# A change to a kernel

A Trainium2 kernel in Tile for eight cores. Each change is traced through the code before it is run; then its result is given, and at the end why.

## The inputs

From the reference program:

~~~python
D_MODEL = 1024
BATCH = 1
SEQ = 512
DEPTH = 1
HG_HEADS = 4
HG_KDIM = 128
HG_VDIM = 128
HG_WIDTH = HG_HEADS * HG_KDIM
HG_CHUNK = 64
ATT_GROUPS = ((128, 1), (512, 4), (2048, 16))
ATT_HEADS_PER_GROUP = 4
ATT_HEAD_DIM = 128
N_ATT_HEADS = ATT_HEADS_PER_GROUP * len(ATT_GROUPS)
ATT_QKV_WIDTH = N_ATT_HEADS * ATT_HEAD_DIM
ATT_WIDTH = ATT_HEADS_PER_GROUP * ATT_HEAD_DIM
ATT_BLOCK = 128
ALIBI_MAX = 8.0
COL_WIDTHS = (HG_WIDTH, HG_WIDTH, HG_HEADS * HG_VDIM, HG_HEADS * HG_VDIM,
              ATT_QKV_WIDTH, ATT_QKV_WIDTH, ATT_QKV_WIDTH, D_MODEL, D_MODEL)
IN_COLS = sum(COL_WIDTHS)
D_FF = 2816
CONV_W = 3
N_MOD = 6
EPS = 1e-6
kernel_name = "hybrid_hgrn2_dilated_attn_convffn_adaln"
_drawn_inputs = setup_float32
def setup_float32(seed: int = 0) -> dict:
    key = jax.random.key(0)
    ks = jax.random.split(key, 18)
    nrm = jax.random.normal
    f32 = jnp.float32
    D = D_MODEL
    return {
        "x": nrm(ks[0], (BATCH, SEQ, D), f32),
        "c": nrm(ks[1], (BATCH, D), f32),
        "w_ada": nrm(ks[2], (DEPTH, D, N_MOD * D), f32) * (0.5 * D ** -0.5),
        "b_ada": nrm(ks[3], (DEPTH, N_MOD * D), f32) * 0.01,
        "g_norm_mix": 1.0 + 0.02 * nrm(ks[4], (DEPTH, D), f32),
        "w_in": nrm(ks[5], (DEPTH, D, IN_COLS), f32) * D ** -0.5,
        "lb_logits": 0.1 * nrm(ks[6], (DEPTH + 1, HG_WIDTH), f32),
        "g_hg_norm": 1.0 + 0.02 * nrm(ks[7], (DEPTH, HG_HEADS, HG_VDIM), f32),
        "w_branch_a": nrm(ks[8], (DEPTH, HG_HEADS * HG_VDIM, D), f32) * (HG_HEADS * HG_VDIM) ** -0.5,
        "w_branch_b": nrm(ks[9], (DEPTH, ATT_WIDTH, D), f32) * ATT_WIDTH ** -0.5,
        "w_out": nrm(ks[10], (DEPTH, D, D), f32) * D ** -0.5,
        "g_norm_ffn": 1.0 + 0.02 * nrm(ks[11], (DEPTH, D), f32),
        "w_up": nrm(ks[12], (DEPTH, D, 2 * D_FF), f32) * D ** -0.5,
        "conv_w": nrm(ks[13], (DEPTH, CONV_W, D_FF), f32) * CONV_W ** -0.5,
        "conv_b": 0.01 * nrm(ks[14], (DEPTH, D_FF), f32),
        "w_down": nrm(ks[15], (DEPTH, D_FF, D), f32) * D_FF ** -0.5,
        "g_final": 1.0 + 0.02 * nrm(ks[16], (D,), f32),
    }
def setup_float32(seed=0):
    import zlib
    import numpy as np
    out = dict(_drawn_inputs(seed))
    spreads = {}
    factors = {'b_ada': 3.143,
     'g_norm_mix': 4.412,
     'lb_logits': 8.0,
     'g_hg_norm': 7.074,
     'g_norm_ffn': 13.767,
     'conv_b': 39.059,
     'g_final': 8.287}
    for name, (base, spread) in spreads.items():
        noise = np.random.default_rng([zlib.crc32(name.encode()), seed]).standard_normal(out[name].shape)
        drawn = base * np.exp(spread * noise) if base else spread * noise
        out[name] = __import__('jax').numpy.asarray(drawn.astype(out[name].dtype))
    for name, factor in factors.items():
        out[name] = (out[name] * factor).astype(out[name].dtype)
    return out
def setup_inputs():
    return {k: jnp.asarray(v).astype(jnp.bfloat16) for k, v in setup_float32(0).items()}
~~~

## The kernel

This version passes the check below. Parts that the changes do not touch are left out, as marked.

~~~python
import contextlib
import numpy as np
import ml_dtypes
from concourse import mybir
import concourse.bass as bass
BF = mybir.dt.bfloat16
F32 = mybir.dt.float32
AF = mybir.ActivationFunctionType
OP = mybir.AluOpType
ENG = mybir.EngineType
G8 = [list(range(8))]
EPS = 1e-6
NEG = -1e30
def input_shard_spec():
    e = ("core_a", "core_b", "hbm")
    return {"conv_w": (None, None, e), "conv_b": (None, e)}
def hgrn_consts():
    t = np.arange(128)
    T = np.zeros((8, 128, 128), np.float32)
    T[0] = (t[:, None] <= t[None, :])
    for li, n in enumerate((64, 32, 16, 8, 4)):
        for c in range(128):
# ... lines 23 to 36 left out
    M = np.zeros((3, 128, 128), np.float32)
# ... lines 38 to 41 left out
    ident = np.eye(128, dtype=np.float32)
    allc = np.concatenate([T, M], 0).transpose(1, 0, 2).reshape(128, 11 * 128)
    return np.concatenate([ident, -ident, allc], 1).astype(ml_dtypes.bfloat16)
def attn_bias():
# ... lines 46 to 48 left out
    for j in range(4):
# ... lines 50 to 55 left out
        for i, b in enumerate((prev, cur, g1, g2)):
            out[j, :, i, :] = b
            out[j, :, 4 + i, :] = b.T
    return out.reshape(4, 128, 1024).astype(np.float32)
def arm_tables():
    out = np.zeros((8, 128, 2048), ml_dtypes.bfloat16)
    h = hgrn_consts()[:, 256:]
    bias = attn_bias()
    for r in range(8):
        if r % 2 == 0:
            out[r, :, 0:11 * 128] = h
        else:
            out[r] = np.ascontiguousarray(bias[r // 2]).view(ml_dtypes.bfloat16)
    return out.reshape(1024, 2048)
MAN = {ENG.SP, ENG.PE, ENG.Activation, ENG.DVE}
def kernel(tc, ins, outs):
    es = contextlib.ExitStack()
    with es:
        es.enter_context(tc.manual_schedule(engines=MAN))
        body(tc, ins, outs, es)
def body(tc, ins, outs, es):
    nc = tc.nc
    V, A, P, T, S = nc.vector, nc.scalar, nc.gpsimd, nc.tensor, nc.sync
# ... lines 79 to 82 left out
    def after(inst, target):
        t = getattr(target, "ins", target)
        tc.add_manual_dep(inst.ins, t.name, sync_dep)
    w_in = ins["w_in"][0].rearrange("(k p) c -> p k c", p=128)
    w_ada = ins["w_ada"][0].rearrange("(k p) c -> p k c", p=128)
    pool = es.enter_context(tc.sbuf_pool(name="main", bufs=1))
    mid_es = contextlib.ExitStack()
    mid = mid_es.enter_context(tc.sbuf_pool(name="mid", bufs=1))
    def tl(shape, dt, name):
        return pool.tile(shape, dt, name=name)
    def ml(shape, dt, name):
        return mid.tile(shape, dt, name=name)
    def rows(name):
        h = ins[name]
        ap = h[:] if len(h.shape) == 1 else h[:, :].flatten() if len(h.shape) == 2 else h[:, :, :].flatten()
        return ap.rearrange("(a b) -> a b", b=128)
    pk1 = tl([76, 128], BF, "pk1")
    S.dma_start(out=pk1[0:8, :], in_=rows("c"))
    idn = tl([128, 256], BF, "idn")
    A.dma_start(out=idn[:], in_=idn_d[:, :])
    ident, nident = idn[:, 0:128], idn[:, 128:256]
    xf = [ml([128, 1024], BF, f"xf{i}") for i in range(4)]
    for i in range(3):
        A.dma_start(out=xf[i][:], in_=ins["x"][0][i * 128:(i + 1) * 128, :])
    ones = tl([128, 128], BF, "ones")
    V.memset(ones[:], 1.0)
    epsb = tl([128, 1], F32, "epsb")
    V.memset(epsb[:], EPS)
    wrm = tl([128, 512], BF, "wrm")
    V.memset(wrm[:], 0.0)
    LNEXP = "natural_log_exp_and_others"
    A.preload_act_table_set("sigmoid_and_others")
    pid = nc.partition_id()
    odd = pid % 2
    pj = pid // 2
    tc.mark_branch_hint_location("arm", hint=1 - odd)
    wada1 = ml([128, 8, 256], BF, "wada1")
    S.dma_start(out=wada1[:], in_=w_ada[:, :, bass.ds(pid * 256, 256)])
    S.dma_start(out=xf[3][:], in_=ins["x"][0][384:512, :])
    S.dma_start(out=pk1[8:16, :], in_=rows("g_norm_mix"))
    S.dma_start(out=pk1[16:64, :], in_=rows("b_ada"))
    S.dma_start(out=pk1[64:72, :], in_=rows("lb_logits"))
    S.dma_start(out=pk1[72:76, :], in_=rows("g_hg_norm"))
    mh = tl([128, 4], F32, "mh")
    P.memset(mh[:], -0.5)
    gs = tl([128, 8, 4, 64], BF, "gs")
    P.memset(gs[:].rearrange("p a b c -> p (a b c)"), 0.0)
    pk2 = tl([28, 128], BF, "pk2")
    P.memset(pk2[:], 0.0)
    yb = tl([128, 8, 64], BF, "yb")
    v1 = tl([128, 76], F32, "v1")
    m1all = tl([128, 8, 2], F32, "m1all")
    Am = tl([128, 8], F32, "Am")
    Bm = tl([128, 8], F32, "Bm")
    hT = ml([128, 8, 512], BF, "hT")
    scb = tl([128, 8], BF, "scb")
    def lnexp(out, src, n):
        A.activation(out, src, AF.Ln, bias=epsb[0:out.shape[0], :], scale=1.0 / n)
        A.activation(out, out, AF.Exp, scale=-0.5)
    def warm(ps, n):
        for _ in range(n):
            T.matmul(ps[:], lhsT=ones[:], rhs=wrm[:], start=True, stop=True)
    with tc.sbuf_pool(name="ph0", bufs=1) as p0, tc.psum_pool(name="ps0", bufs=1) as q0:
        junk = q0.tile([128, 512], F32, name="junk")
        tpc = q0.tile([128, 8], BF, name="tpc")
        mps = q0.tile([128, 2], F32, name="mps")
        tp1 = q0.tile([128, 76], BF, name="tp1")
        tpx = [q0.tile([128, 2, 512], BF, name=f"tpx{k}") for k in range(4)]
        warm(junk, 8)
        sgc = p0.tile([8, 128], F32, name="sgc")
        A.activation(sgc[:], pk1[0:8, :], AF.Sigmoid)
        cs = p0.tile([8, 128], BF, name="cs")
        V.tensor_tensor(out=cs[:], in0=pk1[0:8, :], in1=sgc[:], op=OP.mult)
        T.transpose(tpc[:], cs[:], ident[0:8, 0:8])
        warm(junk, 4)
        m1 = p0.tile([128, 2], F32, name="m1")
        ssa = p0.tile([128, 8], F32, name="ssa")
        rrt = p0.tile([128, 4], F32, name="rrt")
        m1c = None
        def stats(i):
            sq = p0.tile([128, 1024], BF, name=f"sq{i}")
            A.activation(sq[:, 0:576], xf[i][:, 0:576], AF.Square, accum_out=ssa[:, 2 * i:2 * i + 1])
            V.tensor_tensor_reduce(out=sq[:, 576:1024], in0=xf[i][:, 576:1024], in1=xf[i][:, 576:1024], scale=1.0,
                                   scalar=1024 * EPS, op0=OP.mult, op1=OP.add, accum_out=ssa[:, 2 * i + 1:2 * i + 2])
        def rstd(i):
            V.tensor_tensor(out=rrt[:, i:i + 1], in0=ssa[:, 2 * i:2 * i + 1], in1=ssa[:, 2 * i + 1:2 * i + 2], op=OP.add)
            P.tensor_tensor(out=rrt[:, i:i + 1], in0=rrt[:, i:i + 1], in1=mh[:, 0:1], op=OP.pow)
        def norm(i):
            xn = p0.tile([128, 1024], BF, name=f"xn{i}")
            V.tensor_scalar(out=xn[:], in0=xf[i][:], scalar1=rrt[:, i:i + 1], scalar2=32.0, op0=OP.mult, op1=OP.mult)
            for k in range(8):
                T.transpose(tpx[k // 2][:, k % 2, i * 128:(i + 1) * 128], xn[:, k * 128:(k + 1) * 128], ident)
        stats(0)
        V.tensor_copy(scb[:], tpc[:])
        rstd(0)
        stats(1)
        rstd(1)
        norm(0)
        for i in range(2):
            for k in range(8):
                T.matmul(mps[:, i:i + 1], lhsT=wada1[:, k, i * 128:(i + 1) * 128], rhs=scb[:, k:k + 1],
                         start=(k == 0), stop=(k == 7))
        norm(1)
        A.copy(m1[:], mps[:])
        stats(2)
        stats(3)
        rstd(2)
        rstd(3)
        T.transpose(tp1[:], pk1[:], ident[0:76, 0:76])
        V.tensor_copy(v1[:], tp1[:])
        norm(2)
        norm(3)
        with tc.collective(replica_groups=G8, shared_outs=[m1all[:]], sems=1, stream="m") as cc:
            (r,) = cc.sems
            inc = cc.remote_dma_broadcast_einops(m1all[:], m1[:], remote_sem=r, repeat="R p f -> S p R f")
            m1t = cc.last_trigger
            cc.wait_inc(r, inc, acquire=[m1all[:]])
        segs = []
        ev = (512, 0, 1024, 1536, 6656, 7168, 7680, 8192, 8192)
        od = [2048 + (3 * ti + g) * 512 for ti, g in ((0, 0), (1, 0), (0, 1), (1, 1), (0, 2), (1, 2), (2, 0), (2, 1), (2, 2))]
        armt = ml([128, 2048], BF, "armt")
        for i in range(9):
            w = ml([128, 8, 128], BF, f"seg{i}")
            off = pj * 128 + odd * (od[i] - ev[i]) + ev[i]
            d = S.dma_start(out=w[:], in_=w_in[:, :, bass.ds(off, 128)])
            if i == 1:
                after(d, m1t)
            segs.append(w)
            if i == 2:
                S.dma_start(out=armt[:], in_=arm_d[bass.ds(pid * 128, 128), :])
        mv = m1all[:].rearrange("p r i -> p (r i)")
        V.tensor_tensor(out=Bm[:], in0=mv[:, 0:8], in1=v1[:, 16:24], op=OP.add)
        V.tensor_tensor(out=Am[:], in0=mv[:, 8:16], in1=v1[:, 24:32], op=OP.add)
        V.scalar_tensor_tensor(out=Am[:], in0=Am[:], scalar=1.0, in1=v1[:, 8:16], op0=OP.add, op1=OP.mult)
        for k in range(8):
            if k // 2 in (1, 3):
                A.activation(hT[:, k, :], tpx[k // 2][:, k % 2, :], AF.Identity, bias=Bm[:, k:k + 1], scale=Am[:, k:k + 1])
            else:
                V.tensor_scalar(out=hT[:, k, :], in0=tpx[k // 2][:, k % 2, :], scalar1=Am[:, k:k + 1],
                                scalar2=Bm[:, k:k + 1], op0=OP.mult, op1=OP.add)
        warm(junk, 4)
    wada2 = tl([128, 8, 512], BF, "wada2")
    S.dma_start(out=wada2[:], in_=w_ada[:, :, bass.ds(pid * 512 + 2048, 512)])
    wab = tl([128, 8, 1024], BF, "wab")
    S.dma_start(out=wab[:, 0:4, :], in_=ins["w_branch_a"][0].rearrange("(h p) c -> p h c", p=128))
    S.dma_start(out=wab[:, 4:8, :], in_=ins["w_branch_b"][0].rearrange("(h p) c -> p h c", p=128))
    xs = tl([64, 1024], BF, "xs")
    S.dma_start(out=xs[:], in_=ins["x"][0][bass.ds(pid * 64, 64), :])
# ... lines 231 to 236 left out
    S.dma_start(out=pk2[27:28, 0:96], in_=cbd[:, 256:352])
    wout = tl([128, 8, 1024], BF, "wout")
    wo_d = ins["w_out"][0].rearrange("(k p) c -> p k c", p=128)
    S.dma_start(out=wout[:, :, 0:512], in_=wo_d[:, :, 0:512])
    S.dma_start(out=wout[:, :, 512:1024], in_=wo_d[:, :, 512:1024])
    with tc.If(pid % 2 == 0, preferred_fallthrough_block=True, label="arm") as cmp:
        hgrn_arm(tc, nc, segs, armt, pj, hT, v1, ident, ones, gs, yb, lnexp)
    with cmp.Else():
        attn_arm(tc, nc, segs, armt, hT, ident, nident, ones, yb)
    mid_es.close()
    yr = tl([128, 8, 64], BF, "yr")
    gr = tl([128, 8, 256], BF, "gr")
    m2all = tl([128, 8, 4], F32, "m2all")
    with tc.collective(replica_groups=G8, shared_outs=[yr[:]], sems=1, stream="y") as cc:
        (r,) = cc.sems
        inc = cc.remote_dma_broadcast_einops(yr[:], yb[:], remote_sem=r, rearrange="R p S f -> S p R f")
        yt_ = cc.last_trigger
        cc.wait_inc(r, inc, acquire=[yr[:]])
    with tc.collective(replica_groups=G8, shared_outs=[gr[:]], sems=1, stream="g") as cc:
        (r,) = cc.sems
        inc = cc.remote_dma_broadcast_einops(gr[:], gs[:].rearrange("p s c t -> p s (c t)"), remote_sem=r,
                                             rearrange="R p S f -> S p R f")
        gt = cc.last_trigger
# ... lines 260 to 262 left out
    after(S.dma_start(out=wup[:, :, 0:352], in_=wu_d[:, :, bass.ds(pid * 352, 352)]), yt_)
    S.dma_start(out=wup[:, :, 352:704], in_=wu_d[:, :, bass.ds(pid * 352 + 2816, 352)])
    late = es.enter_context(tc.sbuf_pool(name="late", bufs=1, reuse_waits="tile"))
    wdn = late.tile([128, 3, 8, 1024], BF, name="wdn")
    wd_d = ins["w_down"][0].rearrange("(r c) d -> c r d", r=8)
    def load_wdn(n):
        c, h = n // 4, n % 4
        wdt = (128, 128, 96)[c]
        return S.dma_start(out=wdn[0:wdt, c, 2 * h:2 * h + 2, :], in_=wd_d[c * 128:c * 128 + wdt, 2 * h:2 * h + 2, :])
    for n in range(3):
        load_wdn(n)
# ... lines 274 to 283 left out
    tiles = [(0, 128), (128, 128), (256, 96), (352, 128), (480, 128), (608, 96)]
    with tc.sbuf_pool(name="ph2", bufs=1, reuse_waits="tile") as p2, tc.psum_pool(name="ps2", bufs=1, reuse_waits="tile") as q2:
        oT = [q2.tile([128, 4, 64], F32, name=f"oT{i}") for i in range(2)]
        bra = [q2.tile([128, 4, 64], F32, name=f"bra{i}") for i in range(2)]
        brb = [q2.tile([128, 4, 64], F32, name=f"brb{i}") for i in range(2)]
        msc = q2.tile([128, 512], F32, name="msc")
        tpb = q2.tile([128, 1024], BF, name="tpb")
        junk = tpb[:].bitcast(F32)
        m2 = p2.tile([128, 4], F32, name="m2")
        for i in range(4):
            for k in range(8):
                T.matmul(msc[:, i:i + 1], lhsT=wada2[:, k, i * 128:(i + 1) * 128], rhs=scb[:, k:k + 1],
                         start=(k == 0), stop=(k == 7))
        V.tensor_copy(m2[:], msc[:, 0:4])
# ... lines 298 to 302 left out
        tpr = tpb[:, 512:1024].rearrange("p (k t) -> p k t", k=8)
        T.transpose(tp2, pk2[:], ident[0:28, 0:28])
        V.tensor_copy(v2[:], tp2)
        for k in range(8):
            T.transpose(tpr[:, k, :], xs[:, k * 128:(k + 1) * 128], ident[0:64, 0:64])
        A.copy(xT[:], tpr)
        A.preload_act_table_set(LNEXP)
        warm(junk, 2)
        mg = p2.tile([128, 8, 64], BF, name="mg")
        t1 = p2.tile([128, 8, 64], BF, name="t1")
        t2 = p2.tile([128, 8, 64], BF, name="t2")
# ... lines 314 to 321 left out
        m2v = m2all[:].rearrange("p r i -> p (r i)")
        V.tensor_tensor(out=g1p[:], in0=m2v[:, 0:8], in1=v1[:, 32:40], op=OP.add)
        V.tensor_scalar(out=g1p[:], in0=g1p[:], scalar1=1.0, scalar2=None, op0=OP.add)
        V.tensor_tensor(out=B2[:], in0=m2v[:, 8:16], in1=v1[:, 40:48], op=OP.add)
        V.tensor_tensor(out=A2[:], in0=m2v[:, 16:24], in1=v1[:, 48:56], op=OP.add)
        V.scalar_tensor_tensor(out=A2[:], in0=A2[:], scalar=1.0, in1=v2[:, 0:8], op0=OP.add, op1=OP.mult)
        V.tensor_tensor(out=g2p[:], in0=m2v[:, 24:32], in1=v1[:, 56:64], op=OP.add)
        V.tensor_scalar(out=g2p[:], in0=g2p[:], scalar1=1.0, scalar2=None, op0=OP.add)
        gv = gr[:].rearrange("p (j e) f -> p j e f", e=2)
        def bq(x, hf):
            return x[hf][:].rearrange("p (j c) t -> p j (c t)", c=2)
        def b4(x, hf):
            return x[:].rearrange("p (j c) t -> p j (c t)", c=2)[:, 2 * hf:2 * hf + 2, :]
        for hf in range(2):
            gh = gv[:, 2 * hf:2 * hf + 2, 0, :]
# ... lines 337 to 346 left out
        sq2 = p2.tile([128, 8, 64], BF, name="sq2")
        x2a = p2.tile([128, 8, 64], F32, name="x2a")
        ssp = msc[:, 64:128]
        for eh in range(2):
# ... lines 351 to 354 left out
            for e in range(4 * eh, 4 * eh + 4):
                T.matmul(ssp, lhsT=ones[:], rhs=sq2[:, e, :], start=(e == 0), stop=(e == 7))
        V.tensor_tensor(out=x2a[:], in0=x2[:], in1=A2[:].unsqueeze(2).broadcast_to([128, 8, 64]), op=OP.mult)
        ri = p2.tile([128, 64], F32, name="ri")
        hts = []
        lnexp(ri[:], ssp, 1024)
        for h in range(2):
            sl = slice(4 * h, 4 * h + 4)
            V.tensor_tensor(out=x2n[:, sl, :], in0=x2a[:, sl, :], in1=ri[:].unsqueeze(1).broadcast_to([128, 4, 64]), op=OP.mult)
            dst = h2[:, h].rearrange("p r k t -> p r (k t)")
            with tc.collective(replica_groups=G8, shared_outs=[dst], sems=1, stream=f"h{h}") as cc:
                (r,) = cc.sems
                inc = cc.remote_dma_broadcast_einops(dst, x2n[:, sl, :].rearrange("p k t -> p (k t)"),
                                                     remote_sem=r, repeat="R p f -> S p R f")
                hts.append(cc.last_trigger)
                cc.wait_inc(r, inc, acquire=[dst])
        A.preload_act_table_set("gelu_apprx_tanh_and_others")
        warm(junk, 3)
        ubp = bra[0][:, 0, 0:6]
        for i, (o, wdt) in enumerate(tiles):
            for k in range(8):
                T.matmul(ubp[0:wdt, i:i + 1], lhsT=wup[:, k, o:o + wdt], rhs=B2[:, k:k + 1], start=(k == 0), stop=(k == 7))
        for i, (o, wdt) in enumerate(tiles):
            V.tensor_copy(ub[0:wdt, i:i + 1], ubp[0:wdt, i:i + 1])
        warm(junk, 5)
    after(load_wdn(3), hts[0])
    for n in range(4, 12):
        load_wdn(n)
    ar = tl([128, 3, 8, 64], BF, "ar")
    with tc.sbuf_pool(name="ph3", bufs=1, reuse_waits="tile") as p3, tc.psum_pool(name="ps3", bufs=1, reuse_waits="tile") as q3:
        up = [q3.tile([128, 512], F32, name=f"up{i}") for i in range(6)]
        dn = q3.tile([128, 8, 64], F32, name="dn")
        orders = ([0, 3, 1, 4, 2, 5], [0, 1, 2, 3, 4, 5])
        ugs = []
        for i in range(3):
            ug = p3.tile([128, 514], BF, name=f"ug{i}")
            V.memset(ug[:, 0:2], 0.0)
            ugs.append(ug)
        for h in range(2):
            for i in orders[h]:
# ... lines 395 to 401 left out
        def conv(i):
            wdt = tiles[i][1]
            ug = ugs[i]
            A.activation(ug[0:wdt, 2:514], up[i][0:wdt, :], AF.Identity, bias=ub[0:wdt, i:i + 1])
            cw = [16 + 2 * t + i if i < 2 else 22 + t for t in range(3)] + [25 + i]
            y0 = p3.tile([128, 512], BF, name=f"y0{i}")
            y1 = p3.tile([128, 512], BF, name=f"y1{i}")
            y2 = p3.tile([128, 512], BF, name=f"y2{i}")
# ... lines 410 to 413 left out
            V.scalar_tensor_tensor(out=y2[0:wdt, :], in0=ug[0:wdt, 0:512], scalar=v2[0:wdt, cw[0]:cw[0] + 1],
                                   in1=y1[0:wdt, :], op0=OP.mult, op1=OP.add)
            y0s.append(y2)
        def act(i):
            wdt = tiles[i][1]
            gl = p3.tile([128, 512], BF, name=f"gl{i}")
            A.activation(gl[0:wdt, :], y0s[i][0:wdt, :], AF.Gelu_apprx_tanh)
            aT = p3.tile([128, 8, 64], BF, name=f"aT{i}")
            V.scalar_tensor_tensor(out=aT[0:wdt].rearrange("p s t -> p (s t)"), in0=up[3 + i][0:wdt, :],
                                   scalar=ub[0:wdt, 3 + i:4 + i], in1=gl[0:wdt, :], op0=OP.add, op1=OP.mult)
            with tc.collective(replica_groups=G8, shared_outs=[ar[0:wdt, i]], sems=1, stream=f"a{i}") as cc:
                (r,) = cc.sems
                inc = cc.remote_dma_broadcast_einops(ar[0:wdt, i], aT[0:wdt], remote_sem=r, rearrange="R p S f -> S p R f")
                cc.wait_inc(r, inc, acquire=[ar[0:wdt, i]])
# ... lines 428 to 440 left out
        x3 = p3.tile([128, 8, 64], F32, name="x3")
        x3g = p3.tile([128, 8, 64], BF, name="x3g")
        sq3 = p3.tile([128, 8, 64], BF, name="sq3")
        ss3 = q3.tile([64, 8], F32, name="ss3")
        tpo = up[0][0:64, :].bitcast(BF)
        for eh in range(2):
# ... lines 447 to 450 left out
            for e in range(4 * eh, 4 * eh + 4):
                T.matmul(ss3[:, 0:1], lhsT=sq3[:, e, :], rhs=ones[:, 0:1], start=(e == 0), stop=(e == 7))
        for eh in range(2):
            sl = slice(4 * eh, 4 * eh + 4)
            V.tensor_tensor(out=x3g[:, sl, :], in0=x3[:, sl, :], in1=v2[:, 8 + 4 * eh:12 + 4 * eh].unsqueeze(2).broadcast_to([128, 4, 64]), op=OP.mult)
        for e in range(8):
            T.transpose(tpo[:, e * 128:(e + 1) * 128], x3g[:, e, :], ident)
        r3 = p3.tile([64, 1], F32, name="r3")
        lnexp(r3[:], ss3[:, 0:1], 1024)
        yt = p3.tile([64, 1024], BF, name="yt")
        V.tensor_scalar(out=yt[:, 0:512], in0=tpo[:, 0:512], scalar1=r3[:], scalar2=None, op0=OP.mult)
        A.activation(yt[:, 512:1024], tpo[:, 512:1024], AF.Copy, scale=r3[:])
        fo = late.tile([64, 8, 1024], BF, name="fo")
        with tc.collective(replica_groups=G8, shared_outs=[fo[:]], sems=1, stream="o") as cc:
            (r,) = cc.sems
            inc = cc.remote_dma_broadcast_einops(fo[:], yt[:], remote_sem=r, repeat="R p f -> S p R f")
            cc.wait_inc(r, inc, acquire=[fo[:]])
        S.dma_start(out=outs[0][0].rearrange("(r p) d -> p r d", p=64), in_=fo[:])
def hgrn_arm(tc, nc, segs, armt, pj, hT, v1, ident, ones, gs, yb, lnexp):
    V, A, P, T, S = nc.vector, nc.scalar, nc.gpsimd, nc.tensor, nc.sync
    def lv(i):
        return armt[:, i * 128:(i + 1) * 128]
    def mk(i):
        return armt[:, (8 + i) * 128:(9 + i) * 128]
    with tc.sbuf_pool(name="hg", bufs=1, reuse_waits="tile") as p, tc.psum_pool(name="hgps", bufs=1, reuse_waits="tile") as q:
        wf, wq, wi, wg = segs[0:4]
        wgt = segs[4:8]
        def proj(w):
            ps = q.tile([128, 512], F32, name="pj", tag="pj", bufs=2)
            for k in range(8):
                T.matmul(ps[:], lhsT=w[:, k, :], rhs=hT[:, k, :], start=(k == 0), stop=(k == 7))
            return ps
        def bt(shape, name, dt=BF):
            return p.tile(shape, dt, name=name)
        lbt = bt([128, 4], "lbt", F32)
        V.tensor_tensor(out=lbt[:], in0=v1[:, 64:68], in1=v1[:, 68:72], op=OP.subtract)
        lbj = bt([128, 1], "lbj", F32)
        hgs = bt([128, 1], "hgs", F32)
        V.tensor_copy(lbj[:], lbt[:, bass.ds(pj, 1)])
        V.tensor_copy(hgs[:], v1[:, bass.ds(pj + 72, 1)])
        V.tensor_scalar(out=hgs[:], in0=hgs[:], scalar1=0.5, scalar2=None, op0=OP.mult)
        lb = bt([128, 1], "lb", F32)
        oml = bt([128, 1], "oml", F32)
        noml = bt([128, 1], "noml", F32)
        A.activation(lb[:], lbj[:], AF.Sigmoid)
        A.activation(oml[:], lbj[:], AF.Sigmoid, scale=-1.0)
        V.tensor_scalar(out=noml[:], in0=oml[:], scalar1=-0.5, scalar2=None, op0=OP.mult)
        homl = bt([128, 1], "homl", F32)
        V.tensor_scalar(out=homl[:], in0=oml[:], scalar1=0.5, scalar2=None, op0=OP.mult)
        pf = proj(wf)
        sf = bt([128, 512], "sf", F32)
        A.activation(sf[:], pf[:], AF.Sigmoid)
        kT = bt([128, 512], "kT")
        V.tensor_scalar(out=kT[:], in0=sf[:], scalar1=noml[:], scalar2=homl[:], op0=OP.mult, op1=OP.add)
        pq = proj(wq)
        lfT = bt([128, 512], "lfT")
        A.preload_act_table_set("natural_log_exp_and_others")
        A.activation(lfT[:], sf[:], AF.Ln, bias=lb[:], scale=oml[:])
        A.preload_act_table_set("exp_and_others")
        sqg = bt([128, 512], "sqg", F32)
        A.activation(sqg[:], pq[:], AF.Tanh, scale=0.5)
        qT = bt([128, 512], "qT")
        sa = q.tile([128, 4, 128], F32, name="sa", tag="sa", bufs=1)
        V.memset(sa[:].rearrange("p c t -> p (c t)"), 0.0)
        pv = q.tile([128, 4, 128], F32, name="pv", tag="pj", bufs=2)
        for c in range(4):
            for k in range(8):
                T.matmul(pv[:, c, :], lhsT=hT[:, k, c * 128:(c + 1) * 128], rhs=wi[:, k, :], start=(k == 0), stop=(k == 7))
        tlf = q.tile([128, 4, 128], BF, name="tlf", tag="tt", bufs=1)
        for c in range(4):
            T.transpose(tlf[:, c, :], lfT[:, c * 128:(c + 1) * 128], ident)
        lf = bt([128, 4, 128], "lf")
        V.tensor_copy(lf[:], tlf[:])
        V.scalar_tensor_tensor(out=qT[:], in0=sqg[:], scalar=1.0, in1=pq[:], op0=OP.add, op1=OP.mult)
        vt = bt([128, 4, 128], "vt")
        A.copy(vt[:], pv[:])
        def level(i):
            ps = q.tile([128, 4, 128], F32, name="dl", tag="dl", bufs=2)
            for c in range(4):
                T.matmul(ps[:, c, :], lhsT=lf[:, c, :], rhs=lv(i), start=True, stop=True)
            return ps
        def ex(ps, nm, scale=1.0, dt=BF):
            e = bt([128, 512], nm, dt)
            A.activation(e[:], ps[:].rearrange("p c t -> p (c t)"), AF.Exp, scale=scale)
            return e
        def gate(s):
            pp = proj(wgt[s])
            th = bt([128, 512], f"th{s}", F32)
            return pp, th
        def gate_act(s, pp, th):
            A.activation(th[:], pp[:], AF.Tanh, scale=0.5)
            P.tensor_scalar(out=gs[:, :, s, :], in0=th[:].rearrange("p (s t) -> p s t", s=8), scalar1=0.5, scalar2=0.5,
                            op0=OP.mult, op1=OP.add)
        coarse = {}
        def coarse_mul(n, e):
            nb = 512 // (2 * n)
            kk = bt([128, nb, n], f"kk{n}")
            qq = bt([128, nb, n], f"qq{n}")
            ev = e[:].rearrange("p (b h n) -> p b h n", h=2, n=n)
            kv = kT[:].rearrange("p (b h n) -> p b h n", h=2, n=n)
            qv = qT[:].rearrange("p (b h n) -> p b h n", h=2, n=n)
            V.tensor_tensor(out=kk[:], in0=kv[:, :, 0, :], in1=ev[:, :, 0, :], op=OP.mult)
            V.tensor_tensor(out=qq[:], in0=qv[:, :, 1, :], in1=ev[:, :, 1, :], op=OP.mult)
            coarse[n] = (kk, qq)
        def coarse_mm(n):
            kk, qq = coarse[n]
            for b in range(512 // (2 * n)):
                c, s0 = b * 2 * n // 128, b * 2 * n % 128
                T.matmul(sa[s0:s0 + n, c, s0 + n:s0 + 2 * n], lhsT=kk[:, b, :], rhs=qq[:, b, :], start=True, stop=True,
                         skip_group_check=True)
        fine = {}
        def fine_mul(i, e, e2):
            kk = bt([128, 512], f"fk{i}")
            qq = bt([128, 512], f"fq{i}")
            V.tensor_tensor(out=kk[:], in0=kT[:], in1=e2[:], op=OP.mult)
            V.tensor_tensor(out=qq[:], in0=qT[:], in1=e[:], op=OP.mult)
            fine[i] = (kk, qq)
        pts = []
        def fine_mm(i):
            kk, qq = fine[i]
            sm = q.tile([128, 4, 128], F32, name="sm", tag="dl" if i == 5 else "sm", bufs=2 if i == 5 else 1)
            for c in range(4):
                T.matmul(sm[:, c, :], lhsT=kk[:, c * 128:(c + 1) * 128], rhs=qq[:, c * 128:(c + 1) * 128], start=True, stop=True)
            pt = bt([128, 4, 128], f"pt{i}")
            V.tensor_tensor(out=pt[:], in0=sm[:], in1=mk(i - 4).unsqueeze(1).broadcast_to([128, 4, 128]), op=OP.mult)
            pts.append(pt)
        o = q.tile([128, 4, 128], F32, name="o", tag="o", bufs=1)
        l7 = level(7)
        el = ex(l7, "el")
        kd = bt([128, 512], "kd")
        V.tensor_tensor(out=kd[:], in0=kT[:], in1=el[:], op=OP.mult)
        l0 = level(0)
        e0 = ex(l0, "e0", dt=F32)
        pg = proj(wg)
        e64 = ex(level(1), "e64")
        e32 = ex(level(2), "e32")
        g0 = gate(0)
        qi = bt([128, 512], "qi")
        V.tensor_tensor(out=qi[:], in0=qT[:], in1=e0[:], op=OP.mult)
        coarse_mul(64, e64)
        tkd = q.tile([128, 4, 128], BF, name="tkd", tag="tt", bufs=1)
        for c in range(3):
            T.transpose(tkd[:, c, :], kd[:, c * 128:(c + 1) * 128], ident)
        kdt = bt([128, 3, 128], "kdt")
        coarse_mul(32, e32)
# ... lines 596 to 599 left out
        V.scalar_tensor_tensor(out=gg[:], in0=sg[:], scalar=1.0, in1=pg[:], op0=OP.add, op1=OP.mult)
# ... lines 601 to 606 left out
        upd = q.tile([128, 3, 128], F32, name="upd", tag="tt", bufs=1)
        for c in range(3):
            T.matmul(upd[:, c, :], lhsT=kdt[:, c, :], rhs=vt[:, c, :], start=True, stop=True)
        coarse_mul(16, e16)
        l5 = level(5)
# ... lines 612 to 629 left out
        pa = bt([128, 4, 128], "pa")
        A.copy(pa[:], sa[:])
        fine_mul(6, f6, f6n)
        fine_mm(5)
        A.preload_act_table_set("natural_log_exp_and_others")
        fine_mm(6)
        for c in range(4):
            for n, pt in enumerate([pa] + pts[0:2]):
                T.matmul(o[:, c, :], lhsT=vt[:, c, :], rhs=pt[:, c, :], start=(c == 0 and n == 0), stop=False, skip_group_check=True)
            if c:
                T.matmul(o[:, c, :], lhsT=stb[c - 1][:], rhs=qi[:, c * 128:(c + 1) * 128], start=False, stop=False, skip_group_check=True)
        for c in range(4):
            T.matmul(o[:, c, :], lhsT=vt[:, c, :], rhs=pts[2][:, c, :], start=False, stop=True, skip_group_check=True)
        of = o[:].rearrange("p c t -> p (c t)")
        o2 = bt([128, 512], "o2")
        A.activation(o2[:], of, AF.Square)
        og = bt([128, 512], "og", F32)
        V.scalar_tensor_tensor(out=og[:], in0=of, scalar=hgs[:], in1=gg[:], op0=OP.mult, op1=OP.mult)
        ss = q.tile([128, 512], F32, name="ss", tag="tt", bufs=1)
        pp2 = q.tile([128, 512], F32, name="pj", tag="pj", bufs=2)
        for k in range(8):
            T.matmul(pp2[:], lhsT=wgt[2][:, k, :], rhs=hT[:, k, :], start=(k == 0), stop=(k == 7))
            if k == 3:
                T.matmul(ss[:], lhsT=ones[:], rhs=o2[:], start=True, stop=True)
        th2 = bt([128, 512], "th2", F32)
        th3 = bt([128, 512], "th3", F32)
        rl = bt([128, 512], "rl", F32)
        lnexp(rl[:], ss[:], 128)
        V.tensor_tensor(out=yb[:].rearrange("p s t -> p (s t)"), in0=og[:], in1=rl[:], op=OP.mult)
        pp3 = proj(wgt[3])
        A.preload_act_table_set("sigmoid_and_others")
        for s, pp in ((2, pp2), (3, pp3)):
            A.activation(gs[:, :, s, :], pp[:].rearrange("p (s t) -> p s t", s=8), AF.Sigmoid)
def attn_arm(tc, nc, segs, armt, hT, ident, nident, ones, yb):
    V, A, P, T, S = nc.vector, nc.scalar, nc.gpsimd, nc.tensor, nc.sync
    with tc.sbuf_pool(name="at", bufs=1, reuse_waits="tile") as p, tc.psum_pool(name="atps", bufs=1, reuse_waits="tile") as q:
        wt = dict(zip([(0, 0), (1, 0), (0, 1), (1, 1), (0, 2), (1, 2), (2, 0), (2, 1), (2, 2)], segs))
        bt = armt[:].bitcast(F32).rearrange("p (a b) -> p a b", b=128)
        def view(x, g, i):
            if g == 0:
                return x[:, i * 128:(i + 1) * 128]
            return x.rearrange("p (l r) -> p r l", r=4)[:, i, :]
        mx = p.tile([128, 12], F32, name="mx")
        junk = p.tile([128, 256], F32, name="junk")
        qt, kt, vt = {}, {}, {}
        A.preload_act_table_set("natural_log_exp_and_others")
        def qk(ti, g):
            ps = q.tile([128, 512], F32, name="pj", tag="pj", bufs=2)
            for k in range(8):
                T.matmul(ps[:], lhsT=wt[ti, g][:, k, :], rhs=hT[:, k, :], start=(k == 0), stop=(k == 7))
            d = p.tile([128, 512], BF, name=f"qk{ti}{g}")
            if ti == 0:
                A.activation(d[:], ps[:], AF.Copy, scale=float(128 ** -0.5))
                qt[g] = d
            else:
                A.copy(d[:], ps[:])
                kt[g] = d
        def values(g):
            pv = q.tile([128, 4, 128], F32, name="pv", tag="pj", bufs=2)
            for i in range(4):
                for k in range(8):
                    T.matmul(pv[:, i, :], lhsT=view(hT[:, k, :], g, i), rhs=wt[2, g][:, k, :], start=(k == 0), stop=(k == 7))
            v = p.tile([128, 4, 128], BF, name=f"v{g}")
            A.copy(v[:], pv[:])
            vt[g] = v
        def smax0():
            sp = [q.tile([128, 512], F32, name="s", tag="s", bufs=4) for _ in range(2)]
            dst = {0: sp[1][:, 256:384], 1: sp[0][:, 0:256], 2: sp[0][:, 256:512], 3: sp[1][:, 0:256]}
            for n in range(4):
                lo = max(n - 1, 0) * 128
                T.matmul(dst[n], lhsT=qt[0][:, n * 128:(n + 1) * 128], rhs=kt[0][:, lo:(n + 1) * 128], start=True, stop=True)
            for n in range(4):
                b = bt[:, 1, :] if n == 0 else bt[:, 0:2, :].rearrange("p a b -> p (a b)")
                V.tensor_tensor_reduce(out=junk[:, 0:128 if n == 0 else 256], in0=dst[n], in1=b, scale=1.0, scalar=-3e38,
                                       op0=OP.add, op1=OP.max, accum_out=mx[:, n:n + 1])
        def smax(g):
            sp = q.tile([128, 512], F32, name="s", tag="s", bufs=4)
            for i in range(4):
                T.matmul(sp[:, i * 128:(i + 1) * 128], lhsT=view(qt[g][:], g, i), rhs=view(kt[g][:], g, i), start=True, stop=True)
            for i in range(4):
                V.tensor_tensor_reduce(out=junk[:, 0:128], in0=sp[:, i * 128:(i + 1) * 128], in1=bt[:, 1 + g, :],
                                       scale=1.0, scalar=-3e38, op0=OP.add, op1=OP.max, accum_out=mx[:, 4 * g + i:4 * g + i + 1])
        pvs = {}
        def values_part(g, tiles):
            if g not in pvs:
                pvs[g] = q.tile([128, 4, 128], F32, name="pv", tag="pj", bufs=2)
            for i in tiles:
                for k in range(8):
                    T.matmul(pvs[g][:, i, :], lhsT=view(hT[:, k, :], g, i), rhs=wt[2, g][:, k, :], start=(k == 0), stop=(k == 7))
        def values_done(g):
            v = p.tile([128, 4, 128], BF, name=f"v{g}")
            A.copy(v[:], pvs[g][:])
            vt[g] = v
        qk(0, 0)
        qk(1, 0)
        qk(0, 1)
        smax0()
        qk(1, 1)
# ... lines 728 to 734 left out
        mb = p.tile([128, 8], BF, name="mb")
        V.tensor_copy(mb[:, 0:4], mx[:, 0:4])
        V.tensor_tensor(out=mb[:, 4:8], in0=mx[:, 4:8], in1=mx[:, 8:12], op=OP.max)
        values_part(1, (0,))
        rows = []
        for g in range(2):
            rw = q.tile([1, 512], F32, name="s_row", tag="s", bufs=4)
            for i in range(4):
                T.matmul(view(rw[:], g, i), lhsT=mb[:, 4 * g + i:4 * g + i + 1], rhs=nident, start=True, stop=True,
                         skip_group_check=True)
            rows.append(rw)
        nm = p.tile([1, 512], BF, name="nm")
        nm1 = p.tile([1, 512], F32, name="nm1")
        A.copy(nm1[:], rows[0][:])
        V.tensor_tensor(out=nm[:], in0=nm1[:], in1=rows[1][:], op=OP.min)
        values_part(1, (1, 2, 3))
# ... lines 751 to 754 left out
        for key in keys:
            pss[key] = q.tile([128, 4, 128], F32, name="s_t", tag="s", bufs=4)
            if key in ("cur", "prev"):
                T.matmul(pss[key][:].rearrange("p a b -> p (a b)"), lhsT=ones[0:1, :], rhs=nm[:], start=True, stop=False,
                         skip_group_check=True)
            else:
                T.matmul(pss[key][:], lhsT=ones[0:1, :], rhs=nm[:].rearrange("p (l r) -> p r l", r=4), start=True, stop=False,
                         skip_group_check=True)
        def scores(key):
            g = 0 if key in ("cur", "prev") else key
            ps = pss[key]
            lo = 1 if key == "prev" else 0
            for i in range(lo, 4):
                ki = i - 1 if key == "prev" else i
                T.matmul(ps[:, i, :], lhsT=view(kt[g][:], g, ki), rhs=view(qt[g][:], g, i), start=False, stop=True,
                         skip_group_check=True)
            bi = {"prev": 4, "cur": 5, 1: 6, 2: 7}[key]
            sb = p.tile([128, 4, 128], F32, name=f"sb{key}")
            V.tensor_tensor(out=sb[:, lo:4, :], in0=ps[:, lo:4, :],
                            in1=bt[:, bi, :].unsqueeze(1).broadcast_to([128, 4 - lo, 128]), op=OP.add)
            pt = p.tile([128, 4, 128], BF, name=f"pt{key}")
# ... lines 776 to 781 left out
        z = q.tile([128, 512], F32, name="z", tag="z", bufs=1)
        o = q.tile([128, 512], F32, name="o", tag="o", bufs=1)
        jobs = [("cur", 0, i) for i in range(4)] + [("prev", 0, i) for i in range(1, 4)] + [(1, 1, i) for i in range(4)] + [(2, 2, i) for i in range(4)]
        for n, (key, g, i) in enumerate(jobs):
            T.matmul(view(z[:], g, i), lhsT=ones[:], rhs=pts[key][:, i, :], start=(n == 0), stop=(n == len(jobs) - 1),
                     skip_group_check=True)
        lz = p.tile([128, 512], F32, name="lz")
        A.activation(lz[:], z[:], AF.Ln)
        A.activation(lz[:], lz[:], AF.Exp, scale=-1.0)
        for n, (key, g, i) in enumerate(jobs):
            ki = i - 1 if key == "prev" else i
            T.matmul(view(o[:], g, i), lhsT=vt[g][:, ki, :], rhs=pts[key][:, i, :], start=(n == 0), stop=(n == len(jobs) - 1),
                     skip_group_check=True)
        V.tensor_tensor(out=yb[:].rearrange("p s t -> p (s t)"), in0=o[:], in1=lz[:], op=OP.mult)
~~~

## The check

Each version is built for the chip and then run in the instruction-level simulator with its race detector on. The run must end, and the outputs must be finite and agree with the reference within bounds. A version can fail by a data race, a semaphore race, a deadlock, NaN or inf, wrong values, a read of memory that it has not written, or a refusal by the build. The simulator fills memory that was never written with NaN and refuses most reads of bytes that still belong to an earlier tile. Tile gives a tile its slot at its first write; tiles of one tag take their slots in the order in which the code first writes them, while other ready work may be reordered; a deadlock over slots is found when the kernel is built.

## Change 1, to the kernel above

~~~diff
--- before.py
+++ after.py
@@ -142,18 +142,23 @@
     def warm(ps, n):
         for _ in range(n):
             T.matmul(ps[:], lhsT=ones[:], rhs=wrm[:], start=True, stop=True)
+    pj_es = contextlib.ExitStack()
+    qj = pj_es.enter_context(tc.psum_pool(name="pjps", bufs=1))
+    def pj_tile():
+        return qj.tile([128, 512], F32, name="pj", tag="pj", bufs=2)
     with tc.sbuf_pool(name="ph0", bufs=1) as p0, tc.psum_pool(name="ps0", bufs=1) as q0:
         junk = q0.tile([128, 512], F32, name="junk")
-        tpc = q0.tile([128, 8], BF, name="tpc")
-        mps = q0.tile([128, 2], F32, name="mps")
-        tp1 = q0.tile([128, 76], BF, name="tp1")
+        sm0 = q0.tile([128, 512], F32, name="sm0")
+        tpc = sm0[:, 0:4].bitcast(BF)
+        mps = sm0[:, 64:66]
+        tp1 = sm0[:, 128:166].bitcast(BF)
         tpx = [q0.tile([128, 2, 512], BF, name=f"tpx{k}") for k in range(4)]
         warm(junk, 8)
         sgc = p0.tile([8, 128], F32, name="sgc")
         A.activation(sgc[:], pk1[0:8, :], AF.Sigmoid)
         cs = p0.tile([8, 128], BF, name="cs")
         V.tensor_tensor(out=cs[:], in0=pk1[0:8, :], in1=sgc[:], op=OP.mult)
-        T.transpose(tpc[:], cs[:], ident[0:8, 0:8])
+        T.transpose(tpc, cs[:], ident[0:8, 0:8])
         warm(junk, 4)
         m1 = p0.tile([128, 2], F32, name="m1")
         ssa = p0.tile([128, 8], F32, name="ssa")
@@ -173,7 +178,7 @@
             for k in range(8):
                 T.transpose(tpx[k // 2][:, k % 2, i * 128:(i + 1) * 128], xn[:, k * 128:(k + 1) * 128], ident)
         stats(0)
-        V.tensor_copy(scb[:], tpc[:])
+        V.tensor_copy(scb[:], tpc)
         rstd(0)
         stats(1)
         rstd(1)
@@ -183,13 +188,13 @@
                 T.matmul(mps[:, i:i + 1], lhsT=wada1[:, k, i * 128:(i + 1) * 128], rhs=scb[:, k:k + 1],
                          start=(k == 0), stop=(k == 7))
         norm(1)
-        A.copy(m1[:], mps[:])
+        A.copy(m1[:], mps)
         stats(2)
         stats(3)
         rstd(2)
         rstd(3)
-        T.transpose(tp1[:], pk1[:], ident[0:76, 0:76])
-        V.tensor_copy(v1[:], tp1[:])
+        T.transpose(tp1, pk1[:], ident[0:76, 0:76])
+        V.tensor_copy(v1[:], tp1)
         norm(2)
         norm(3)
         with tc.collective(replica_groups=G8, shared_outs=[m1all[:]], sems=1, stream="m") as cc:
@@ -221,6 +226,12 @@
                 V.tensor_scalar(out=hT[:, k, :], in0=tpx[k // 2][:, k % 2, :], scalar1=Am[:, k:k + 1],
                                 scalar2=Bm[:, k:k + 1], op0=OP.mult, op1=OP.add)
         warm(junk, 4)
+    pj01 = []
+    for w in segs[0:2]:
+        ps = pj_tile()
+        for k in range(8):
+            T.matmul(ps[:], lhsT=w[:, k, :], rhs=hT[:, k, :], start=(k == 0), stop=(k == 7))
+        pj01.append(ps)
     wada2 = tl([128, 8, 512], BF, "wada2")
     S.dma_start(out=wada2[:], in_=w_ada[:, :, bass.ds(pid * 512 + 2048, 512)])
     wab = tl([128, 8, 1024], BF, "wab")
@@ -240,10 +251,11 @@
     S.dma_start(out=wout[:, :, 0:512], in_=wo_d[:, :, 0:512])
     S.dma_start(out=wout[:, :, 512:1024], in_=wo_d[:, :, 512:1024])
     with tc.If(pid % 2 == 0, preferred_fallthrough_block=True, label="arm") as cmp:
-        hgrn_arm(tc, nc, segs, armt, pj, hT, v1, ident, ones, gs, yb, lnexp)
+        hgrn_arm(tc, nc, segs, pj01, pj_tile, armt, pj, hT, v1, ident, ones, gs, yb, lnexp)
     with cmp.Else():
-        attn_arm(tc, nc, segs, armt, hT, ident, nident, ones, yb)
+        attn_arm(tc, nc, segs, pj01, pj_tile, armt, hT, ident, nident, ones, yb)
     mid_es.close()
+    pj_es.close()
     yr = tl([128, 8, 64], BF, "yr")
     gr = tl([128, 8, 256], BF, "gr")
     m2all = tl([128, 8, 4], F32, "m2all")
@@ -369,14 +381,13 @@
                 hts.append(cc.last_trigger)
                 cc.wait_inc(r, inc, acquire=[dst])
         A.preload_act_table_set("gelu_apprx_tanh_and_others")
-        warm(junk, 3)
         ubp = bra[0][:, 0, 0:6]
         for i, (o, wdt) in enumerate(tiles):
             for k in range(8):
                 T.matmul(ubp[0:wdt, i:i + 1], lhsT=wup[:, k, o:o + wdt], rhs=B2[:, k:k + 1], start=(k == 0), stop=(k == 7))
         for i, (o, wdt) in enumerate(tiles):
             V.tensor_copy(ub[0:wdt, i:i + 1], ubp[0:wdt, i:i + 1])
-        warm(junk, 5)
+        warm(junk, 8)
     after(load_wdn(3), hts[0])
     for n in range(4, 12):
         load_wdn(n)
@@ -466,7 +477,7 @@
             inc = cc.remote_dma_broadcast_einops(fo[:], yt[:], remote_sem=r, repeat="R p f -> S p R f")
             cc.wait_inc(r, inc, acquire=[fo[:]])
         S.dma_start(out=outs[0][0].rearrange("(r p) d -> p r d", p=64), in_=fo[:])
-def hgrn_arm(tc, nc, segs, armt, pj, hT, v1, ident, ones, gs, yb, lnexp):
+def hgrn_arm(tc, nc, segs, pj01, pj_tile, armt, pj, hT, v1, ident, ones, gs, yb, lnexp):
     V, A, P, T, S = nc.vector, nc.scalar, nc.gpsimd, nc.tensor, nc.sync
     def lv(i):
         return armt[:, i * 128:(i + 1) * 128]
@@ -476,7 +487,7 @@
         wf, wq, wi, wg = segs[0:4]
         wgt = segs[4:8]
         def proj(w):
-            ps = q.tile([128, 512], F32, name="pj", tag="pj", bufs=2)
+            ps = pj_tile()
             for k in range(8):
                 T.matmul(ps[:], lhsT=w[:, k, :], rhs=hT[:, k, :], start=(k == 0), stop=(k == 7))
             return ps
@@ -497,12 +508,11 @@
         V.tensor_scalar(out=noml[:], in0=oml[:], scalar1=-0.5, scalar2=None, op0=OP.mult)
         homl = bt([128, 1], "homl", F32)
         V.tensor_scalar(out=homl[:], in0=oml[:], scalar1=0.5, scalar2=None, op0=OP.mult)
-        pf = proj(wf)
+        pf, pq = pj01
         sf = bt([128, 512], "sf", F32)
         A.activation(sf[:], pf[:], AF.Sigmoid)
         kT = bt([128, 512], "kT")
         V.tensor_scalar(out=kT[:], in0=sf[:], scalar1=noml[:], scalar2=homl[:], op0=OP.mult, op1=OP.add)
-        pq = proj(wq)
         lfT = bt([128, 512], "lfT")
         A.preload_act_table_set("natural_log_exp_and_others")
         A.activation(lfT[:], sf[:], AF.Ln, bias=lb[:], scale=oml[:])
@@ -512,7 +522,7 @@
         qT = bt([128, 512], "qT")
         sa = q.tile([128, 4, 128], F32, name="sa", tag="sa", bufs=1)
         V.memset(sa[:].rearrange("p c t -> p (c t)"), 0.0)
-        pv = q.tile([128, 4, 128], F32, name="pv", tag="pj", bufs=2)
+        pv = pj_tile()[:].rearrange("p (a b) -> p a b", a=4)
         for c in range(4):
             for k in range(8):
                 T.matmul(pv[:, c, :], lhsT=hT[:, k, c * 128:(c + 1) * 128], rhs=wi[:, k, :], start=(k == 0), stop=(k == 7))
@@ -523,7 +533,7 @@
         V.tensor_copy(lf[:], tlf[:])
         V.scalar_tensor_tensor(out=qT[:], in0=sqg[:], scalar=1.0, in1=pq[:], op0=OP.add, op1=OP.mult)
         vt = bt([128, 4, 128], "vt")
-        A.copy(vt[:], pv[:])
+        A.copy(vt[:], pv)
         def level(i):
             ps = q.tile([128, 4, 128], F32, name="dl", tag="dl", bufs=2)
             for c in range(4):
@@ -646,7 +656,7 @@
         og = bt([128, 512], "og", F32)
         V.scalar_tensor_tensor(out=og[:], in0=of, scalar=hgs[:], in1=gg[:], op0=OP.mult, op1=OP.mult)
         ss = q.tile([128, 512], F32, name="ss", tag="tt", bufs=1)
-        pp2 = q.tile([128, 512], F32, name="pj", tag="pj", bufs=2)
+        pp2 = pj_tile()
         for k in range(8):
             T.matmul(pp2[:], lhsT=wgt[2][:, k, :], rhs=hT[:, k, :], start=(k == 0), stop=(k == 7))
             if k == 3:
@@ -660,7 +670,7 @@
         A.preload_act_table_set("sigmoid_and_others")
         for s, pp in ((2, pp2), (3, pp3)):
             A.activation(gs[:, :, s, :], pp[:].rearrange("p (s t) -> p s t", s=8), AF.Sigmoid)
-def attn_arm(tc, nc, segs, armt, hT, ident, nident, ones, yb):
+def attn_arm(tc, nc, segs, pj01, pj_tile, armt, hT, ident, nident, ones, yb):
     V, A, P, T, S = nc.vector, nc.scalar, nc.gpsimd, nc.tensor, nc.sync
     with tc.sbuf_pool(name="at", bufs=1, reuse_waits="tile") as p, tc.psum_pool(name="atps", bufs=1, reuse_waits="tile") as q:
         wt = dict(zip([(0, 0), (1, 0), (0, 1), (1, 1), (0, 2), (1, 2), (2, 0), (2, 1), (2, 2)], segs))
@@ -674,8 +684,11 @@
         qt, kt, vt = {}, {}, {}
         A.preload_act_table_set("natural_log_exp_and_others")
         def qk(ti, g):
-            ps = q.tile([128, 512], F32, name="pj", tag="pj", bufs=2)
-            for k in range(8):
+            if g == 0:
+                ps = pj01[ti]
+            else:
+                ps = pj_tile()
+            for k in range(8 if g else 0):
                 T.matmul(ps[:], lhsT=wt[ti, g][:, k, :], rhs=hT[:, k, :], start=(k == 0), stop=(k == 7))
             d = p.tile([128, 512], BF, name=f"qk{ti}{g}")
             if ti == 0:
@@ -685,7 +698,7 @@
                 A.copy(d[:], ps[:])
                 kt[g] = d
         def values(g):
-            pv = q.tile([128, 4, 128], F32, name="pv", tag="pj", bufs=2)
+            pv = pj_tile()[:].rearrange("p (a b) -> p a b", a=4)
             for i in range(4):
                 for k in range(8):
                     T.matmul(pv[:, i, :], lhsT=view(hT[:, k, :], g, i), rhs=wt[2, g][:, k, :], start=(k == 0), stop=(k == 7))
@@ -712,13 +725,13 @@
         pvs = {}
         def values_part(g, tiles):
             if g not in pvs:
-                pvs[g] = q.tile([128, 4, 128], F32, name="pv", tag="pj", bufs=2)
+                pvs[g] = pj_tile()[:].rearrange("p (a b) -> p a b", a=4)
             for i in tiles:
                 for k in range(8):
                     T.matmul(pvs[g][:, i, :], lhsT=view(hT[:, k, :], g, i), rhs=wt[2, g][:, k, :], start=(k == 0), stop=(k == 7))
         def values_done(g):
             v = p.tile([128, 4, 128], BF, name=f"v{g}")
-            A.copy(v[:], pvs[g][:])
+            A.copy(v[:], pvs[g])
             vt[g] = v
         qk(0, 0)
         qk(1, 0)
~~~

### Trace

Step 1. Hunks, in order.
- A new PSUM pool `pjps` is opened before `ps0`. `pj_tile()` gives `[128, 512]` F32 tiles of tag `pj`, bufs 2.
- `tpc`, `mps`, `tp1` become views of one tile `sm0`: F32 columns 0:4, 64:66 and 128:166. The uses lose their `[:]`.
- After `ph0`/`ps0` close, `segs[0]` and `segs[1]` are projected into two `pj` tiles kept in `pj01`, ahead of the `tc.If`.
- Both arms receive `pj01` and `pj_tile`. `pj_es.close()` follows `mid_es.close()`.
- In `ps2`, `warm(junk, 3)` goes and `warm(junk, 5)` becomes 8.
- `hgrn_arm`: `proj`, `pv`, `pp2` use `pj_tile`; `pf, pq = pj01`.
- `attn_arm`: `qk` with g == 0 takes `pj01[ti]`; `qk(…, 1)`, `values` and `values_part` use `pj_tile`.

Step 2. Do the PSUM banks fit? In `ps0`: `junk` 1, `sm0` 1, four `tpx` of 2·512·2 = 2048 bytes, 4 banks. With `pjps` at 2 that is 8. Arm hgrn: `sa` 1, `tt` 1, `dl` 2, `sm` 1, `o` 1, plus 2, is 8. Arm attn: `s` 4, `z` 1, `o` 1, plus 2, is 8. `ps2` holds 6 + `msc` + `tpb` = 8, and `pj_es.close()` comes before it. The sum is exactly full everywhere and fits.

Step 3. Are the views of `sm0` the right shape? `sm0[:, 0:4].bitcast(BF)` is `[128, 8]`, the transpose of `cs [8,128]`. `sm0[:, 128:166]` is 38 words, 76 bf16, the transpose of `pk1 [76,128]`. Both have unit step, an even count and a word-aligned start, which is the case where the Trainium skill's page "PSUM — Partial Sum Buffer" says each 2-byte transposed element lands at its own address. Legal.

Step 4. Does sharing a bank damage the accumulation in `mps`? PE is in `MAN`, so its order is the printed one: `tpc`, warms on `junk`, `norm(0)` into `tpx`, then column 64 for k = 0..7, column 65 for k = 0..7, `norm(1)`, then `tp1`. When column 65 starts at k = 0 it clears column 64's bits, but that sum is complete and its data stay. `tp1` arrives after both groups. No open group is cleared.

Step 5. Can two engines meet in that bank? `V.tensor_copy(scb[:], tpc)` reads it; the first `mps` matmul reads `scb`, so it follows the copy. `A.copy(m1[:], mps)` reads it while `T.transpose(tp1, …)` would write disjoint columns. All are views of one tile, and same-bank accesses of two engines within one tensor are serialised by Tile. The transpose waits for the ACT copy; that copy needs only `mps`, which is earlier on PE. There is neither a collision nor a cycle here.

Step 6. Are the hoisted projections the right ones? On an even core `ev[0]` = 512 is `wf` and `ev[1]` = 0 is `wq`, matching `pf, pq = pj01`. On an odd core the first two `od` entries are (0,0) and (1,0), matching `qk(0, 0)` with `pj01[0]` and `qk(1, 0)` with `pj01[1]`. `hT` is written for k = 0..7 before. The values agree, and `range(8 if g else 0)` adds nothing for g = 0.

Step 7. Do the `ps2` warms harm anything? `junk` is `tpb` viewed as F32. The `xT` copy from `tpr` precedes, and an earlier `warm(junk, 2)` already overwrites the bank. Moving three more to the end touches no live value.

Step 8. How do the two slots of `pj` turn inside the first arm? `pj01[0]` takes slot 0 and `pj01[1]` slot 1, both before the `If`. In `hgrn_arm` the third tile is `pv`, first written by `T.matmul(pv[:, c, :], …)`. It needs a slot, so one `pj01` tile must be released. Within that arm, `A.activation(sf[:], pf[:], AF.Sigmoid)` is the only use of `pf` and comes earlier.

Step 9. Is that the last accessor of `pj01[0]`? No. The same tile object is passed to `attn_arm` in `cmp.Else()`, where `qk(0, 0)` has `ps = pj01[ti]` and `A.activation(d[:], ps[:], AF.Copy, …)`. `pj01[1]` is read by `A.copy(d[:], ps[:])` in `qk(1, 0)`. A tile's release depends on all of its accessors, so both releases depend on instructions in the Else block.

Step 10. Following the dependency: `pv` in the If block waits for a release; that release waits for ACT instructions in the Else block; an If block is scheduled as one discrete unit and the Else comes after it. The If block contains further `pj` tiles (`pg`, the gates, `pp2`, `pp3`), so it cannot be finished with two slots held. The Else reader cannot be scheduled until the If block is done. The slots close a cycle when the kernel is built. Only one arm runs on a given core, but the release is not said to be made separately per branch. Formerly every `pj` tile was created, used and released inside one arm's own pool, so no such release crossed the branches.

Step 11. Could the slot instead simply be handed over at `pv`? Then the Else block would read `pj01[0]` after its tile had given up the slot, an access to a lost tile. Only a slot state forked at the branch would save both arms; no printed line does that. In the Else arm, `qk(0, 1)` as the third tile follows the reads of both `pj01` tiles.

Step 12. Other places, among them lines 728 to 734 and 596 to 629, are left out and their `pj` users cannot be counted, but `pv` already decides. Closing `mid` and then `pjps` touches different memories.

Step 13. Weighing: bank sharing, shapes, values and warms all close. The fault that remains is the `pj` tag rotating inside the If block while both of its slots are held by tiles that the Else block still reads. It is met at build, before any simulation. The forecast is a slot deadlock, with some room left for a builder that treats the two branches separately.

Verdict before the run: it deadlocks (chance of passing: 40 in 100).

### Result

The version deadlocked.

~~~text
concourse.bass_interp.DeadlockException: Deadlock detected!
Tile pj_383 (needed by I-384, InstMatmult from kernel.py::528) is waiting for a slot of tag 'pj' (without tag= or offset=, a tile's tag is its name) of pool 'pjps' (bufs=2); all of that tag's slots are held by pj_304, pj_313.
If the tiles on a line above must be live at the same time, raise bufs= for their tag or give some of them another tag.
Core 0, ins I-385, InstMatmult from kernel.py::528 deadlocked waiting for instruction I-384, InstMatmult from kernel.py::528 to start in instruction I-385
Core 0, ins I-386, InstMatmult from kernel.py::528 deadlocked waiting for instruction I-385, InstMatmult from kernel.py::528 to start in instruction I-386
Core 0, ins I-393, InstMatmult from kernel.py::528 deadlocked waiting for instruction I-392, InstMatmult from kernels/tile_own_5
~~~

## Trying a fix

Step 10 found this: `pj_383`, needed by I-384 at kernel.py::528, is `pv` in `hgrn_arm`; holders `pj_304` and `pj_313` are the `pj01` tiles of steps 8 and 9. The last message line is cut. Repair: two permanent tiles, rewritten in turn, need no release inside an arm.

~~~diff
--- before.py
+++ after.py
@@ -145,6 +145,8 @@
     pj_es = contextlib.ExitStack()
     qj = pj_es.enter_context(tc.psum_pool(name="pjps", bufs=1))
+    pjt = [qj.tile([128, 512], F32, name=f"pj{i}") for i in range(2)]
     def pj_tile():
-        return qj.tile([128, 512], F32, name="pj", tag="pj", bufs=2)
+        pjt.append(pjt.pop(0))
+        return pjt[-1]
     with tc.sbuf_pool(name="ph0", bufs=1) as p0, tc.psum_pool(name="ps0", bufs=1) as q0:
         junk = q0.tile([128, 512], F32, name="junk")
~~~

No write in either arm asks for a slot; it waits only for earlier accesses to the same tile. The pool still takes two banks, so the total stays eight. The new risk is a tile rewritten before its old reader is coded. The printed users alternate safely: `pv` follows the read of `pf`, and `pg` follows both reads of `pq`. The second gate and the late attention values rest partly on left-out lines, but their order is likely safe. Chance of passing: 84 in 100.

The patched version passed the check.

The run confirms that `pjt`, two tiles rewritten in turn, cures the fault; the patched version was not run on a chip. Not confirmed alone is the order of the left-out users, which the forecast called likely. "No write in either arm asks for a slot" holds only for `pj`: `sa`, `dl` and `s` still do. Given up is taking whichever bank frees first. No other printed place needs mending.

## Why change 1 failed

The rule that decides comes from the description of Tile: a tile's release depends on all its accessors, and an If block is scheduled as one discrete unit. A slot wanted inside the block therefore cannot wait for readers in the Else block that follows.

Before the change every `pj` tile came from the arm's own pool `q`, so all its readers lay in that arm.

On a chip. The build stops while the instructions are being ordered, so no program exists and nothing reaches a chip.

The trace in hindsight. The forecast was right, by the true cause. Steps 8 to 10 decided it, and they hold. Recounted: banks are 2 + 6 in `ps0`, 6 + 2 in `hgrn_arm`, 6 + 2 in `attn_arm` and 8 in `ps2`; `tp1` is 38 words for 76 bf16.

The result settles the doubt in steps 11 and 13: the two `pj01` tiles were not released separately in each branch. Step 12 leaves the lines left out between 596 and 629 and from 728 to 734 uncounted (line 600 and lines 607 to 611 are printed and ask for no `pj` tile), and the verdict did not rest on them. The trace named no second fault. The sharing of `sm0` that step 5 closed remains in the patched version, which passed.

To carry over. When tiles are written above a `tc.If` and read in its Else block or after it, check whether the If block asks for another tile of the same tag. If such tiles hold every slot of the tag, the block waits for readers in the Else block, or for readers after it that `tc.manual_schedule` keeps there, and these are scheduled only after it. A request in the Else block is harmless where the tag's pool is opened inside that arm, as it was before the change, and the tile whose slot it needs has all its readers coded before it.
